# A change to a kernel

A Trainium2 kernel in Tile. Each change is traced through the code before it is run; then its result is given, and at the end why.

## The inputs

From the reference program:

~~~python
D_MODEL = 1024
BATCH = 1
SEQ = 512
DEPTH = 2
GRID_W = 64
CTX_LEN = 256
N_MIXERS = 2
N_ATTN_LAYERS = (DEPTH + N_MIXERS - 1) // N_MIXERS
N_RET_LAYERS = DEPTH // N_MIXERS
HEAD_DIM = 64
N_HEADS = D_MODEL // HEAD_DIM
N_KV_HEADS = N_HEADS // 4
GQA_GROUP = N_HEADS // N_KV_HEADS
WINDOW = 128
ATTN_BLOCK = 128
ATTN_PROJ = (N_HEADS + 2 * N_KV_HEADS) * HEAD_DIM
RET_HEADS = D_MODEL // 256
RET_QK_DIM = D_MODEL // RET_HEADS
RET_V_DIM = 2 * D_MODEL // RET_HEADS
RET_VWIDTH = 2 * D_MODEL
RET_CHUNK = 128
RET_PROJ = 2 * D_MODEL + 2 * RET_VWIDTH
D_FF = -(-8 * D_MODEL // (3 * 256)) * 256
ROPE_BASE = 10000.0
EPS = 1e-6
NEG_INF = -1e30
kernel_name = 'hybrid_swa_sink_retention_dit'
_drawn_inputs = setup_inputs
def setup_inputs(seed: int = 0) -> dict:
    key = jax.random.key(seed)
    ks = jax.random.split(key, 19)
    f32 = jnp.float32
    def nrm(k, shape, scale):
        return jax.random.normal(k, shape, f32) * scale
    gamma = 1.0 - 2.0 ** (-5.0 - np.arange(RET_HEADS))
    decay_init = jnp.asarray(np.log(gamma / (1.0 - gamma)), dtype=f32)
    return {
        'x': nrm(ks[0], (BATCH, SEQ, D_MODEL), 1.0),
        'c': nrm(ks[1], (BATCH, D_MODEL), 1.0),
        'ctx': nrm(ks[2], (BATCH, CTX_LEN, D_MODEL), 1.0),
        'c_ctx': nrm(ks[3], (D_MODEL,), 1.0),
        'ada_w': nrm(ks[4], (DEPTH, D_MODEL, 6 * D_MODEL), 0.5 * D_MODEL ** -0.5),
        'ada_b': nrm(ks[5], (DEPTH, 6 * D_MODEL), 0.02),
        'norm1_g': 1.0 + nrm(ks[6], (DEPTH, D_MODEL), 0.02),
        'norm2_g': 1.0 + nrm(ks[7], (DEPTH, D_MODEL), 0.02),
        'ffn_w_in': nrm(ks[8], (DEPTH, D_MODEL, 2 * D_FF), D_MODEL ** -0.5),
        'ffn_w_out': nrm(ks[9], (DEPTH, D_FF, D_MODEL), D_FF ** -0.5),
        'attn_w_qkv': nrm(ks[10], (N_ATTN_LAYERS, D_MODEL, ATTN_PROJ), D_MODEL ** -0.5),
        'attn_q_norm': 1.0 + nrm(ks[11], (N_ATTN_LAYERS, HEAD_DIM), 0.02),
        'attn_k_norm': 1.0 + nrm(ks[12], (N_ATTN_LAYERS, HEAD_DIM), 0.02),
        'attn_sink': nrm(ks[13], (N_ATTN_LAYERS, N_HEADS), 0.5),
        'attn_w_o': nrm(ks[14], (N_ATTN_LAYERS, N_HEADS * HEAD_DIM, D_MODEL), (N_HEADS * HEAD_DIM) ** -0.5),
        'ret_w_qkvg': nrm(ks[15], (N_RET_LAYERS, D_MODEL, RET_PROJ), D_MODEL ** -0.5),
        'ret_decay_logit': decay_init[None, None, :] + nrm(ks[16], (N_RET_LAYERS, 2, RET_HEADS), 0.01),
        'ret_gn_g': 1.0 + nrm(ks[17], (N_RET_LAYERS, RET_VWIDTH), 0.02),
        'ret_w_o': nrm(ks[18], (N_RET_LAYERS, RET_VWIDTH, D_MODEL), RET_VWIDTH ** -0.5),
    }
def setup_inputs(seed=0):
    import zlib
    import numpy as np
    out = dict(_drawn_inputs(seed))
    spreads = {}
    factors = {'norm1_g': 7.681,
     'norm2_g': 6.412,
     'attn_q_norm': 8.0,
     'attn_k_norm': 8.0,
     'attn_sink': 8.0,
     'ret_gn_g': 8.0}
    for name, (base, spread) in spreads.items():
        noise = np.random.default_rng([zlib.crc32(name.encode()), seed]).standard_normal(out[name].shape)
        drawn = base * np.exp(spread * noise) if base else spread * noise
        out[name] = jnp.asarray(drawn.astype(out[name].dtype))
    for name, factor in factors.items():
        out[name] = (out[name] * factor).astype(out[name].dtype)
    return out
~~~

## The kernel

This version passes the check below. Parts that the changes do not touch are left out, as marked.

~~~python
import math
from contextlib import ExitStack
import concourse.bass as bass
import concourse.tile as tile
from concourse import mybir
from concourse._compat import with_exitstack
F32 = mybir.dt.float32
F32R = mybir.dt.float32r
BF16 = mybir.dt.bfloat16
AF = mybir.ActivationFunctionType
ALU = mybir.AluOpType
P = 128
D = 1024
KT = D // P
SX = 512
SC = 256
HD = 64
NH = 16
NKV = 4
# ... lines 20 to 25 stand in the diff
WO_ADA = [(0, d) for d in range(8)]
SPLIT_AT = (2, 4)
HALVES = (slice(0, 256), slice(256, 512))
C_ADAB = 0
# ... lines 30 to 37 left out
N_SMALL = C_C + 16
NM = 7
# ... lines 40 to 46 stand in the diff
    NTOK = (SX, SC)
    grid = ctx.enter_context(tc.tile_pool(name="grid", bufs=1, side="right"))
    nc.vector.memset(grid.tile([P, 56], F32, name="off_grid"), 0.0)
    cp = ctx.enter_context(tc.tile_pool(name="cp", bufs=1, reuse_waits="tile"))
    rp = ctx.enter_context(tc.tile_pool(name="rp", bufs=1, reuse_waits="tile"))
    psJ = ctx.enter_context(tc.tile_pool(name="psJ", bufs=1, reuse_waits="tile", space=PSUM))
    def T(pool, cols, tag, bufs, dt=F32):
        return pool.tile([P, cols], dt, tag=tag, bufs=bufs, name=tag)
    def pj(n=512):
        return T(psJ, 512, "pj", 2)[:, :n]
# ... lines 57 to 60 left out
    ones = cp.tile([P, P], F32, name="ones_sb")
    nc.gpsimd.memset(ones, 1.0)
    eps = sm_t[:, C_EPS:C_EPS + 1]
# ... lines 64 to 69 stand in the diff
    nc.vector.tensor_scalar(qk_gain[:, 0:1], sm_t[:, C_QG:C_QG + 1], -0.25, None, op0=mult)
    nc.vector.tensor_scalar(qk_gain[:, 1:2], sm_t[:, C_KG:C_KG + 1], -2.0, None, op0=mult)
    nsink = cp.tile([P, NH], F32, name="nsink")
# ... lines 73 to 75 left out
    def after(ins, others):
        for o in others:
            tc.add_manual_dep(ins.ins, o.ins.name, order, reason="table set turn")
    def ln_exp_turn():
        pre = nc.scalar.preload_act_table_set("natural_log_exp_and_others")
        after(pre, turn["silu"])
        turn.update(pre=pre, lnexp=[], silu=[])
    def lnexp(*args, **kw):
        ins = nc.scalar.activation(*args, **kw)
# ... lines 85 to 88 left out
        ins = nc.scalar.activation(out_, in_, AF.Silu)
        after(ins, turn["silu"][:1] or turn["lnexp"])
        turn["silu"].append(ins)
    def fold_gain(l, s, which, d0=0, d1=8):
        g0 = (2 * l + which) * 8
        nc.vector.scalar_tensor_tensor(acol[l, s, which][:, d0:d1], mods[l, s][:, 3 * which + 1, d0:d1], 1.0,
                                       gm2[:, g0 + d0:g0 + d1], add, mult)
    wpos, wsel, ring = [0], [0], []
    def w_raw(pool=None, bufs=2):
        raw = T(pool or rp, 1024, "wraw", bufs)
        nc.sync.dma_start(raw, wst[wpos[0]])
        wpos[0] += 1
        return raw
    def w_parts(pool, own=2):
        bufs = own
        if ring:
            pool, bufs = ring[wsel[0] % len(ring)], 2
        elif wsel[0] % (2 + own) < 2:
            pool, bufs = rp, 2
        wsel[0] += 1
        return T(pool, 1024, "whi", bufs, F32R), T(pool, 1024, "wlo", bufs, F32R)
    def next_w(pool, own=2, raw=None, behind=(), late=()):
        raw = raw or w_raw()
        w = w_parts(pool, own)
        after(split(raw, *w, behind), late)
        return w
    def mm3(o, w, x, first, last):
        whi, wlo = w
        xhi, xlo = x
        nc.tensor.matmul(o, whi, xhi, start=first, stop=False)
        nc.tensor.matmul(o, wlo, xhi, start=False, stop=False)
        return nc.tensor.matmul(o, whi, xlo, start=False, stop=last)
# ... lines 121 to 123 left out
    def project_pair(ws, hs, os, between=None, at=2):
# ... lines 125 to 129 left out
    def split(t, hi, lo, behind=()):
        after(nc.scalar.copy(hi, t), behind)
        return nc.vector.tensor_tensor(lo, t, hi, op=sub)
    def load_stream(s, engines=(nc.sync, nc.sync)):
        res = []
# ... lines 135 to 148 left out
    def t_sq(n):
        return T(rp, 512, "sq", 2)[:, :n]
    def t_hn(n):
        return T(rp, 512, "hn", 2)[:, :n]
    def t_y(s):
        return T(rp, NTOK[s], f"y{s}", 1)
    def neg_half_rstd(y, z, tot, count, behind=()):
        after(lnexp(y, tot, AF.Ln, scale=1.0 / count, bias=eps), behind)
        lnexp(y, y, AF.Exp, scale=-0.5)
        ins = nc.scalar.activation(z, y, AF.Square, scale=0.5 / math.sqrt(count))
# ... lines 159 to 161 left out
    ssq = [None, None]
    def add_square(s, k, t, c=slice(None), eng=nc.vector, tmp=t_sq, fresh=True):
        if k == 0:
            if fresh:
                ssq[s] = t_y(s)
            return nc.scalar.activation(ssq[s][:, c], t[:, c], AF.Square)
        sq = tmp(NTOK[s])[:, c]
        ins = nc.scalar.activation(sq, t[:, c], AF.Square)
        eng.tensor_tensor(ssq[s][:, c], ssq[s][:, c], sq, op=add)
        return ins
    def rms(s, c=slice(None), bank=pj, behind=()):
        y = ssq[s][:, c]
        n = y.shape[1]
        tot = bank()[:, :n]
        after(nc.tensor.matmul(tot, ones, y, start=True, stop=True), behind)
        return neg_half_rstd(y, t_sq(n), tot, D)
    hpool = [None, None]
    def t_h(s):
        return T(hpool[s] or hpool[0], 512, ("h", "hc")[s], (16, 8)[s], F32R)
    def off_grid(pool, cols):
        nc.gpsimd.memset(T(pool, cols, "off%d" % cols, 1), 0.0)
    def h_tiles(s):
        hi = t_h(s)
# ... lines 185 to 187 left out
    def modulate(l, s, which, k, res, h, c=slice(None), t=None, behind=()):
# ... lines 189 to 192 left out
        hi, lo = h[0][:, c], h[1][:, c]
        b = mods[l, s][:, 3 * which, k:k + 1]
        nc.scalar.activation(hi, t, AF.Identity, bias=b)
# ... lines 196 to 202 left out
    def gated_add(s, l, part, d, o, res):
        return nc.vector.scalar_tensor_tensor(res[d], o, mods[l, s][:, part, d:d + 1], res[d], mult, add)
    def cond_rows(pool):
        cr = T(pool, 2048, "crow", 1)
        nc.sync.dma_start(cr, crow.broadcast_to([P, 2048]))
        for i in range(2):
            silu(cr[:, i * 1024:(i + 1) * 1024], cr[:, i * 1024:(i + 1) * 1024])
        return cr
    def ada_tile(l, part, d, streams, cr, behind, room):
        j = part * 8 + d
        w, res = T(room, 1024, "adaw", 1 if l else 3), []
# ... lines 214 to 221 left out
    A = ExitStack()
    psA = A.enter_context(tc.tile_pool(name="psA", bufs=1, reuse_waits="tile", space=PSUM))
    hpool[0] = A.enter_context(tc.tile_pool(name="hA", bufs=1, reuse_waits="tile", side="right"))
# ... lines 225 to 242 left out
    def ada_unit(u, w, bank=pT, ccol=ccol):
        part, d0 = u // 2, u % 2 * 4
# ... lines 245 to 249 left out
        rows = t_sq(P)
# ... lines 251 to 274 left out
        rows = t_sq(256)
# ... lines 276 to 281 left out
        bias = sm_t[:, C_ADAB:C_ADAB + 16].rearrange("p (f d) -> p f d", f=2)[:, :, 2 * q:2 * q + 2]
# ... lines 283 to 290 left out
    akv = AK.enter_context(tc.tile_pool(name="akv", bufs=1, reuse_waits="tile"))
    psS = ExitStack()
    ps_v = psS.enter_context(tc.tile_pool(name="psS", bufs=1, reuse_waits="tile", space=PSUM))
    St = ExitStack()
    st_p = St.enter_context(tc.tile_pool(name="st", bufs=1, reuse_waits="tile"))
    h = [[], []]
    raw = []
# ... lines 298 to 335 left out
    def squares0(s, ks=range(KT)):
# ... lines 337 to 342 left out
        rms(s, bank=pT)
    def hidden0(s, *ks, between=()):
        y, ts = ssq[s], []
# ... lines 346 to 359 left out
        ks = (2 * q, 2 * q + 1)
        turns = [(j, i, k) for k in ks for j in range(2) for i in range(2)] + [(j, 2, k) for j in range(2) for k in ks]
# ... lines 362 to 369 left out
        first = None
# ... lines 371 to 443 left out
        for i, (hi, lo) in enumerate(q0_rows):
# ... lines 445 to 460 left out
    ap = At.enter_context(tc.tile_pool(name="ap", bufs=1, reuse_waits="tile"))
    kx, kc = {}, {}
    off_grid(ap, 16)
    def key_parts(e, src, tag="k", bufs=8):
# ... lines 465 to 469 left out
        src = src[64 * e:64 * e + 64, :]
# ... lines 471 to 477 left out
    def make_q(j, rows=None):
# ... lines 479 to 567 left out
    psA2 = At.enter_context(tc.tile_pool(name="psA2", bufs=1, reuse_waits="tile", space=PSUM))
# ... lines 569 to 572 left out
    class Block:
# ... lines 574 to 636 left out
        def output(self):
# ... lines 638 to 640 left out
            for i, r in enumerate(self.factors if self.plain else ()):
                e, c = i % 2, slice(i // 2 * P, i // 2 * P + P)
                ins = nc.tensor.matmul(factor[64 * e:64 * e + 64, c], r.broadcast_to([P, 64]), ident, start=True, stop=True)
                tc.add_manual_dep(ins.ins, self.last.ins.name, run_dep, reason="value products in one run")
# ... lines 645 to 647 left out
            for ki, (t, tt) in enumerate(zip(self.keys, self.tt)):
                vg = vt[t][:, g * HD:(g + 1) * HD]
                f, l = ki == 0, ki == len(self.keys) - 1
                for e in range(2):
                    ins = nc.tensor.matmul(O[64 * e:64 * e + 64, :], vg, tt[:, 256 * e:256 * e + 256], start=f, stop=l)
                    if f:
                        tc.add_manual_dep(ins.ins, self.last.ins.name, run_dep, reason="value products in one run")
# ... lines 655 to 682 left out
    def splits_o(g, s, bp):
        def head(e):
            def go(behind):
                src = o_raw[g, s, bp][:, e * 256:e * 256 + 256]
                if o_t[s][2 * g + e] is None:
                    o_t[s][2 * g + e] = h_tiles(s)
                hi, lo = o_t[s][2 * g + e]
                cs = slice(bp * 256, bp * 256 + 256)
# ... lines 691 to 696 stand in the diff
    key_factor(2)
    for e in range(2):
# ... lines 699 to 701 left out
    t1 = cp.tile([P, 8], F32, name="lg_t1")
    t2 = cp.tile([P, 8], F32, name="lg_t2")
    t3 = cp.tile([P, 8], F32, name="lg_t3")
    after(nc.scalar.activation(t1, dec, AF.Abs), [turn["pre"], mask_end])
    lnexp(t1, t1, AF.Exp, scale=-1.0)
    nc.vector.tensor_scalar(t2, t1, 2.0, None, op0=add)
    nc.vector.reciprocal(t2, t2)
    nc.vector.tensor_tensor(t1, t1, t2, op=mult)
    nc.vector.tensor_tensor(t2, t1, t1, op=mult)
# ... lines 711 to 715 left out
    nc.vector.tensor_scalar(t1, dec, 0.0, None, op0=ALU.min)
# ... lines 717 to 727 left out
        ins = gated_add(1, 0, 2, d, o, cres)
# ... lines 729 to 732 left out
    late = [context[0], latent[0], context[1], latent[1], latent[2], latent[3]]
    parts_o = [p for sb in ((0, 0, 0), (0, 1, 0), (1, 1, 0), (2, 1, 0), (0, 0, 1), (1, 0, 0), (1, 0, 1),
                            (2, 0, 0), (2, 0, 1)) for p in splits_o(*sb)]
    PARTS_AT = {(2, 4): 2, (2, 5): 3, (3, 0): 3, (3, 1): 2, (3, 2): 2, (3, 3): 2, (3, 4): 2, (3, 5): 2}
    for g in range(NKV):
# ... lines 738 to 743 stand in the diff
                    piece()
            if (g, i) >= SPLIT_AT:
                first = len(parts_o) == 18
                for _ in range(PARTS_AT[g, i]):
                    parts_o.pop(0)([copy])
                if first:
                    wo0 = wpos[0]
                    cres = load_stream(1)
# ... lines 752 to 756 left out
    xr = load_stream(0)
    At.close()
    AK.close()
# ... lines 760 to 766 stand in the diff
    wsel[0] = 2
    ada_wo = [(part, d) for part in (3, 4) for d in range(4, KT)]
    for d4 in range(0, KT, 4):
        wpos[0] = wo0 + max(d4, 2)
        w = [next_w(wo_p) if d > 1 else wo_w[d] for d in range(d4, d4 + 4)]
        if d4 == 0:
            cr = cond_rows(wo_p)
# ... lines 774 to 788 left out
    def product(o, a, b, c0, first):
        for k in range(4):
            ws = slice(c0 + k * P, c0 + (k + 1) * P)
            (whi, wlo), (xhi, xlo) = (t[:, ws] for t in b), a(k)
            for i, (p, r) in enumerate(((whi, xhi), (wlo, xhi), (whi, xlo))):
                nc.tensor.matmul(o, p, r, start=first and k + i == 0, stop=k == 3 and i == 2,
                                 skip_group_check=not first)
    def quarter_sums(g, u, behind=(), later=()):
        l_, r_ = slice(0, 512), slice(512, 1024)
# ... lines 798 to 803 left out
    F = ExitStack()
    psF = F.enter_context(tc.tile_pool(name="psF", bufs=1, reuse_waits="tile", space=PSUM))
    Q = ExitStack()
    hq = Q.enter_context(tc.tile_pool(name="hq", bufs=1, reuse_waits="tile", side="right"))
    fp = F.enter_context(tc.tile_pool(name="fp", bufs=1, reuse_waits="tile"))
# ... lines 809 to 816 stand in the diff
        h1 = THIRDS[0]
        for k in range(KT):
            t, b, (hi, lo) = tm[k], mods[0, 0][:, 3, k:k + 1], A[k, 0]
            nc.vector.scalar_tensor_tensor(t[:, 0:SX], xr[k], acol[0, 0, 1][:, k:k + 1], ssq[0], mult, mult)
            ins = nc.scalar.activation(hi, t[:, h1], AF.Identity, bias=b)
            end = nc.vector.scalar_tensor_tensor(lo, t[:, h1], b, hi, add, sub)
# ... lines 823 to 825 left out
        rms(1, behind=behind)
# ... lines 827 to 837 left out
    park = T(fp, 2048, "crow", 1)
    def token_sums():
        h1, h2 = THIRDS
        for k in range(4):
# ... lines 842 to 851 stand in the diff
    def last_sum():
        for k in range(4):
            S[4, k] = parts(quarter())
            split(park[:, k * 384:(k + 1) * 384], *S[4, k])
# ... lines 856 to 873 stand in the diff
        return o
    def gate_half(w, i):
        t = t_hn(384)
# ... lines 877 to 889 stand in the diff
            t = t_sq(384)
            silu(t, X)
            finish_half(a, i, t, Y)
            if i == 0:
# ... lines 894 to 926 stand in the diff
        nc.vector.tensor_tensor(c11, c11, X, op=add)
# ... lines 928 to 989 stand in the diff
            more = T(fp, 2048, "crow", 1)
            w += [more[:, i * 512:(i + 1) * 512] for i in range(4)]
        for k in range(KT):
            nc.sync.dma_start(w[k], adaN[u, k // 2][:, k % 2 * 512:k % 2 * 512 + 512])
# ... lines 994 to 1044 stand in the diff
    qw = R.enter_context(tc.tile_pool(name="qw", bufs=1, reuse_waits="tile"))
    qa = R.enter_context(tc.tile_pool(name="qa", bufs=1, reuse_waits="tile"))
    qp = R.enter_context(tc.tile_pool(name="qp", bufs=1, reuse_waits="tile"))
    W4 = lambda n: T(psR, 512, n, 2)
# ... lines 1049 to 1058 stand in the diff
        nc.sync.dma_start(raw, wst[i])
        return raw
    def add_chunk(raw, i):
        nc.gpsimd.dma_start(raw, wst[i], accum_op=add)
    def split_chunk(raw, behind=()):
# ... lines 1064 to 1070 stand in the diff
        def of(n):
            if isinstance(n, int):
                return lambda k: [a[:, HALVES[n % 2 if n < 3 else n == 3]] for a in sums[2 * k + (n in (2, 3))]]
            return lambda k: first(4 * (n[1] == "2") + k, int(n[0]) - 1)
        return of
    def token_sums(hm, part, sh2, sums, behind=(), ops=(add, sub)):
        q1, q2 = HALVES
        shift = mods[1, 0][:, part]
        plus, minus = ops
        nc.vector.tensor_tensor(sh2[:, 0:4], shift[:, 0:4], shift[:, 4:8], op=plus)
        for k in range(4):
            t1, t2 = hm[k], hm[k + 4]
# ... lines 1083 to 1086 left out
            nc.vector.scalar_tensor_tensor(t2[:, q1], t2[:, q1], shift[:, k + 4:k + 5], t1[:, q1], add, minus)
            other_sums.append((t2, *sums[2 * k]))
        return mid
# ... lines 1090 to 1110 stand in the diff
        neg_half_rstd(ssq[1], t_sq(SC), ctx_sum[0], D, behind)
        h, last = norm_mod(1, 1, 0, cres)
        h_ctx.extend(h)
        return last
    def context_half(i):
        return lambda k: h_ctx[4 * i + k]
    def product_q(o, a, w, first):
        for k in range(4):
            xhi, xlo = a(k)
            for e in range(2):
                ws = slice(k * 256 + e * P, k * 256 + e * P + P)
# ... lines 1122 to 1125 left out
    def product_v(os, a, w, first, tiles=(0, 1), by_k=False):
# ... lines 1127 to 1134 left out
    def rope_pair(o, cos1, sin1, behind=()):
        res = []
# ... lines 1137 to 1145 left out
    def strips(hd, behind=()):
# ... lines 1147 to 1158 left out
        sums = []
# ... lines 1160 to 1173 left out
    def values_first(w, by_k=False):
        Y = [W4("Z"), W4("Z")]
        ins = product_v(Y, quarter_of("11"), w, True, by_k=by_k)
        vt = [T(rp, 512, "res", 12) for _ in range(4)]
        for t in range(2):
            nc.scalar.copy(vt[t], Y[t])
        return w, Y, vt, ins
    def context_values(w):
# ... lines 1182 to 1193 stand in the diff
        def other_values():
            b21 = [split_chunk(chunk(bv + i)) for i in (2, 3)]
            Xv = [W4("X"), W4("X")]
# ... lines 1197 to 1212 left out
        Y, X, kc = W4("Y"), W4("X"), W4("X")
# ... lines 1214 to 1238 left out
        w1 = split_chunk(r11)
        first = [] if hd else [last_split[0]]
        for ins in later:
# ... lines 1242 to 1288 left out
        gate = [T(qa, 512, "gate", 4) for _ in range(4)]
# ... lines 1290 to 1343 left out
        w1 = []
# ... lines 1345 to 1350 left out
        last = hd == RH - 1
# ... lines 1352 to 1365 left out
        lnexp(r, var, AF.Ln, bias=eps)
# ... lines 1367 to 1381 left out
        tps, turns = [], []
# ... lines 1383 to 1435 left out
        hM, hW, hX = (ctx.enter_context(tc.tile_pool(name=n, bufs=1, reuse_waits="tile", side="right"))
                      for n in ("hM", "hW", "hX"))
        ahead = []
        def first_weights(room, behind=()):
# ... lines 1440 to 1446 left out
        hm = [T(hM, 512, "hm", 8) for _ in range(KT)]
# ... lines 1448 to 1452 left out
        def second_norm(k, c, behind=()):
# ... lines 1454 to 1478 left out
        norm_end.append(rms(0, HALVES[0], behind=behind))
# ... lines 1480 to 1482 left out
    F = ExitStack()
    psF = F.enter_context(tc.tile_pool(name="psF", bufs=1, reuse_waits="tile", space=PSUM))
    fa = F.enter_context(tc.tile_pool(name="fa", bufs=1, reuse_waits="tile"))
    fp = F.enter_context(tc.tile_pool(name="fp", bufs=1, reuse_waits="tile"))
    ring += [rp, rp, hW, hW, fp, fp]
    wsel[0] = 4
# ... lines 1489 to 1492 left out
    def new_act():
        return T(fa, 512, "ax", 10, F32R), T(fa, 512, "ax", 10, F32R)
# ... lines 1495 to 1499 left out
        first_mult.append(nc.vector.tensor_tensor(t, t, uo, op=mult))
        first_end.append(split(t, *act))
        return act
    def first_two():
        banks = [(T(psF, 512, "X", 2), T(psF, 512, "Y", 2)) for _ in range(2)]
        for i in (1, 0):
            c = HALVES[i]
            for f, (go, uo) in enumerate(banks):
                project_pair(ahead[2 * f:2 * f + 2], half(i), (go[:, c], uo[:, c]), second_half if i > f else None, 5)
        return [finish(*b) for b in banks]
    def plain(w):
        go, uo = T(psF, 512, "X", 2), T(psF, 512, "Y", 2)
        for i, c in enumerate(HALVES):
            project(w[0], half(i), go[:, c])
            project(w[1], half(i), uo[:, c])
        return finish(go, uo)
    def seven(late=()):
# ... lines 1517 to 1525 left out
        X, Y, Z = (T(psF, 512, n, 2)[:, 0:SC] for n in "XYZ")
        t, up = t_hn(SX), t_sq(SX)
# ... lines 1528 to 1545 left out
        nc.vector.tensor_tensor(t, t, up, op=mult)
# ... lines 1547 to 1549 left out
    pending, copies, late = [], [], ()
    def act_parts(behind=()):
        ends = []
# ... lines 1553 to 1558 left out
    def output(acts, final):
        gsz = len(acts)
        nd = 1024 // (gsz * P)
        w, adds = [], []
        for d in range(KT):
            while len(w) * nd <= d:
                w.append(next_w(fp, 4, behind=ends if final and len(w) > 1 else copies[len(w):len(w) + 1]))
            wd = w[d // nd]
            o = pj()
            for k in range(gsz):
                c0 = k * nd * P + (d % nd) * P
                mm3(o, (wd[0][:, c0:c0 + P], wd[1][:, c0:c0 + P]), acts[k], k == 0, k == gsz - 1)
            ins = gated_add(0, 1, 5, d, o, xr)
            adds.append(ins)
            if len(first_adds) < 2:
                first_adds.append(ins)
                after(first_mult[2], [ins])
            if final:
                nc.sync.dma_start(out[:, d, :], xr[d])
        return adds[3:4]
    first = first_two()
    f, prev = 0, None
    for gsz in FFN_GROUPS:
        acts = []
# ... lines 1583 to 1594 left out
        prev = acts
    ends = act_parts()
# ... lines 1597 to 1600 left out
def _weight_stream(np, qkv, wo0, ffn_in, ffn_out, qkvg, wo1):
# ... lines 1602 to 1615 left out
    def ffn(w_in, w_out):
        def output(f0, gsz):
            nd = 1024 // (gsz * P)
            rows = w_out[f0 * P:(f0 + gsz) * P].reshape(gsz, P, D).transpose(1, 0, 2)
            for i in range(D // (nd * P)):
                ch.append(rows[:, :, i * nd * P:(i + 1) * nd * P].reshape(P, 1024))
        f0, prev = 0, None
        for gsz in FFN_GROUPS:
            for f in range(f0, f0 + gsz):
                ch.append(_cols(w_in, 128 * f, 128))
                ch.append(_cols(w_in, DFF + 128 * f, 128))
                if f == f0 and prev is not None:
                    output(*prev)
# ... lines 1629 to 1635 stand in the diff
        q = qkvg[:, 256 * hd:256 * hd + 256][:, perm].reshape(2, 4, P, 256).transpose(0, 2, 1, 3)
        ch += [k[0].reshape(P, 1024), k[1].reshape(P, 1024), q[0].reshape(P, 1024), q[1].reshape(P, 1024)]
# ... lines 1638 to 1640 left out
        rows = wo1[512 * hd:512 * hd + 512].reshape(4, P, D).transpose(1, 0, 2)
        for i in range(4):
# ... lines 1643 to 1648 stand in the diff
    pos = np.arange(SX)
    ar = ((pos // 64).astype(np.float32)[:, None] * inv).astype(np.float64)
# ... lines 1651 to 1653 left out
def _tables(np):
    f = np.float32
    consts = np.zeros((P, 256), f)
# ... lines 1657 to 1665 left out
    masks = np.concatenate([mz, mz, ml, mz, mr, mz, mz], 1).astype(f)
    cr, sr, cc, sc = _angles(np, 64)
    cos = np.concatenate([cr, cr, cc, cc], 1).T
    sin = np.concatenate([-sr, sr, -sc, sc], 1).T
    tabs0 = np.stack([np.concatenate([cos, cos]), np.concatenate([sin, sin])], 1)
    cr, sr, cc, sc = _angles(np, 256)
    tabs1 = np.stack([np.concatenate([cr, cc], 1).T, np.concatenate([sr, sc], 1).T], 1)
# ... lines 1673 to 1675 left out
    jtab = np.concatenate([j, np.maximum(dlt, 0), np.maximum(-dlt, 0),
                           (dlt >= 0).astype(f), (dlt <= 0).astype(f)], 1).astype(f)
    return consts, masks, np.ascontiguousarray(tabs0), np.ascontiguousarray(tabs1), jtab
def _layout(np, x, c, ctx, c_ctx, ada_w, ada_b, norm1_g, norm2_g, ffn_w_in, ffn_w_out, attn_w_qkv,
            attn_q_norm, attn_k_norm, attn_sink, attn_w_o, ret_w_qkvg, ret_decay_logit, ret_gn_g, ret_w_o):
    f = np.float32
    xT = np.ascontiguousarray(x[0].T.reshape(KT, P, SX).transpose(1, 0, 2))
    cT = np.ascontiguousarray(ctx[0].T.reshape(KT, P, SC).transpose(1, 0, 2))
    crow = np.concatenate([c[0], c_ctx])[None]
    small = np.zeros((P, N_SMALL), f)
# ... lines 1686 to 1696 left out
    consts, masks, tabs0, tabs1, jtab = _tables(np)
    adaN = np.ascontiguousarray(ada_w[0].reshape(4, 2, P, 12, 512).transpose(3, 0, 2, 1, 4).reshape(12, 4, P, D))
    adaQ = np.ascontiguousarray(ada_w[0, :, :2048].reshape(2, 4, P, 2, 4, 256).transpose(4, 3, 0, 2, 1, 5)
# ... lines 1700 to 1707 stand in the diff
    from concourse.bass_utils import run_bass_kernel_spmd
    nc = bacc.Bacc("TRN2", target_bir_lowering=False, num_devices=1)
    arrs = _layout(np, **{k: np.asarray(v) for k, v in inputs.items()})
    arrays, args = {}, []
    for name, a in arrs.items():
        arrays[f"in_{name}_dram"] = a
        args.append(nc.dram_tensor(f"in_{name}_dram", a.shape, mybir.dt.from_np(a.dtype),
                                   kind="ExternalInput").ap())
# ... lines 1716 to 1721 left out
~~~

## The check

Each version is built for the chip and then run in the instruction-level simulator with its race detector on. The run must end, and the outputs must be finite and agree with the reference within bounds. A version can fail by a data race, a semaphore race, a deadlock, NaN or inf, wrong values, a read of memory that it has not written, or a refusal by the build. The simulator fills memory that was never written with NaN and refuses most reads of bytes that still belong to an earlier tile. Tile gives a tile its slot at its first write; tiles of one tag take their slots in the order in which the code first writes them, while other ready work may be reordered; a deadlock over slots is found when the kernel is built.

## Change 1, to the kernel above

~~~diff
--- before.py
+++ after.py
@@ -20,6 +20,11 @@
 DFF = 2816
 FT = DFF // P
 FFN_GROUPS = (2, 4, 4, 4, 4, 4)
+PAIRS = FT // 2
+TURN = [p + PAIRS * j for p in range(PAIRS) for j in range(2)]
+GU_BATCH, GU_BATCHES = 5, 4
+ROW = 8192
+FO_BATCHES = (6, 5)
 RH = 4
 EPS = 1e-6
 UNITS = (4, 5, 8, 6)
@@ -40,7 +45,7 @@
 PRB = 9
 TTB = 8
 @with_exitstack
-def dit_kernel(ctx, tc, xT, cT, crow, small, consts, masks, tabs0, tabs1, jtab, adaQ, adaN, adaT, wst, out):
+def dit_kernel(ctx, tc, xT, cT, crow, small, consts, masks, tabs0, tabs1, jtab, adaQ, adaN, adaT, wst, wgu, wfo, out):
     nc = tc.nc
     mult, add, sub = ALU.mult, ALU.add, ALU.subtract
     PSUM = bass.MemoryType.PSUM
@@ -64,6 +69,7 @@
     mods = {(l, s): cp.tile([P, 6, 8], F32, name=f"mod{l}{s}") for l in range(2) for s in range(2)}
     acol = {(l, s, w): cp.tile([P, 8], F32, name=f"acol{l}{s}{w}")
             for l, s, w in ((0, 0, 0), (0, 1, 0), (0, 0, 1), (0, 1, 1), (1, 0, 0), (1, 1, 0), (1, 0, 1))}
+    ngate = cp.tile([P, 2, 8], F32, name="ngate")
     gm2 = cp.tile([P, 32], F32, name="gm2")
     nc.vector.tensor_scalar(gm2, sm_t[:, C_G:C_G + 32], -2.0, None, op0=mult)
     qk_gain = cp.tile([P, 2], F32, name="qk_gain")
@@ -691,6 +697,35 @@
                 split(src, hi[:, cs], lo[:, cs], behind)
             return go
         return [head(0), head(1)]
+    dp = ctx.enter_context(tc.tile_pool(name="dp", bufs=1, space=bass.MemoryType.DRAM))
+    flat = lambda t: t.rearrange("a p n -> (a p n)").rearrange("(x y) -> x y", y=2048)
+    gu_sum = [dp.tile([2, GU_BATCH, P, 512], F32, name=f"gu_sum{b}") for b in range(GU_BATCHES)]
+    fo_sum = [dp.tile([4, n, P, 512], F32, name=f"fo_sum{b}") for b, n in enumerate(FO_BATCHES)]
+    def sum_copy(dst, src, behind):
+        after(nc.sync.dma_start(flat(dst), flat(src)), [behind])
+    def sum_add(dst, src, behind):
+        after(nc.gpsimd.dma_start(flat(dst), flat(src), accum_op=add, max_dma_last_dim=ROW), [behind])
+    def gu_steps(b):
+        rows = slice(2 + b * GU_BATCH, 2 + (b + 1) * GU_BATCH)
+        t = gu_sum[b]
+        return [lambda a: sum_copy(t[0], wgu[0, rows], a), lambda a: sum_copy(t[1], wgu[2, rows], a),
+                lambda a: sum_add(t[0], wgu[2, rows], a), lambda a: sum_add(t[1], wgu[3, rows], a)]
+    def fo_steps(b):
+        rows = slice(sum(FO_BATCHES[:b]), sum(FO_BATCHES[:b + 1]))
+        t = fo_sum[b]
+        return [lambda a: sum_copy(t[3], wfo[0, rows], a), lambda a: sum_copy(t[2], wfo[2, rows], a),
+                lambda a: sum_add(t[3], wfo[2, rows], a), lambda a: sum_add(t[2], wfo[3, rows], a),
+                lambda a: sum_copy(t[0], t[3], a), lambda a: sum_add(t[0], wfo[3, rows], a),
+                lambda a: sum_copy(t[1], t[0], a), lambda a: sum_add(t[1], wfo[1, rows], a)]
+    sum_turns = {}
+    def spread(steps, turns):
+        for st, n in zip(steps, turns):
+            sum_turns.setdefault(n, []).append(st)
+    spread(gu_steps(0), (1, 2, 4, 5))
+    spread(gu_steps(1), (5, 6, 8, 9))
+    spread(gu_steps(2), (9, 10, 12, 13))
+    spread(gu_steps(3), (13, 14, 16, 17))
+    spread(fo_steps(0), (3, 7, 11, 15, 17, 19, 21, 23))
     for piece in make_q(1):
         piece()
     rope_key(kn[2])
@@ -738,6 +773,8 @@
         final = g == NKV - 1
         for i, (s, b) in enumerate((latent + context, latent + context, mixed, late)[g]):
             copy = attend(g, s, b)
+            for st in sum_turns.get(6 * g + i, ()):
+                st(copy)
             first_copy = first_copy if i else copy
             if not final and i in (1, 3):
                 for piece in make_q(2 * g + 2 + i // 3):
@@ -760,7 +797,6 @@
     PLAIN = 2
     WIDE = SX + SC
     THIRDS = (slice(0, 384), slice(384, WIDE))
-    ACT = 1600
     E = ExitStack()
     ep = E.enter_context(tc.tile_pool(name="ep", bufs=1, reuse_waits="tile"))
     wo_p = A.enter_context(tc.tile_pool(name="wo", bufs=1, reuse_waits="tile"))
@@ -809,8 +845,8 @@
     quarter = lambda: T(hq, 768, "aq", 20, F32R)
     parts = lambda t: (t[:, 0:384], t[:, 384:768])
     bank = lambda n: T(psF, 512, n, 2)[:, 0:384]
-    fp32 = [T(ep, ACT, "act", 5) for _ in range(4)]
-    tm = [fp32[k % 4][:, k // 4 * WIDE:(k // 4 + 1) * WIDE] for k in range(KT)]
+    op_t = lambda: T(ep, WIDE, "op", 10)
+    tm = [op_t() for _ in range(KT)]
     A = {(k, 0): parts(T(ep, 768, "aq", 8, F32R)) for k in range(KT)}
     A.update({(k, 1): parts(quarter()) for k in range(KT)})
     def latent_shape():
@@ -842,10 +878,10 @@
             t1, t2 = tm[k], tm[k + 4]
             for j in (k, k + 4):
                 nc.scalar.activation(tm[j][:, h1], tm[j][:, h1], AF.Identity, bias=mods[0, 0][:, 3, j:j + 1])
-            nc.vector.tensor_tensor(t2[:, h2], t1[:, h2], t2[:, h2], op=add)
+            nc.vector.tensor_tensor(t2[:, h2], t1[:, h2], t2[:, h2], op=sub)
             nc.vector.tensor_tensor(t1[:, h2], t1[:, h1], t1[:, h2], op=sub)
             nc.vector.tensor_tensor(t1[:, h1], t2[:, h2], t1[:, h1], op=sub)
-            nc.vector.tensor_tensor(park[:, k * 384:(k + 1) * 384], t2[:, h1], t1[:, h1], op=sub)
+            nc.vector.tensor_tensor(park[:, k * 384:(k + 1) * 384], t2[:, h1], t1[:, h1], op=add)
             for n, t in ((1, t2[:, h2]), (3, t1[:, h2]), (2, t1[:, h1])):
                 S[n, k] = parts(quarter())
                 split(t, *S[n, k])
@@ -856,18 +892,27 @@
     S = {}
     operand = {"11": lambda k: A[k, 0], "12": lambda k: A[k + 4, 0], "22": lambda k: A[k + 4, 1],
                **{n: (lambda k, n=n: S[n, k]) for n in (1, 2, 3, 4)}}
-    def new_act():
-        a = T(ep, ACT, "act", 5, F32R)
-        c0 = 2 * SX + 48 * (made[0] > 0)
-        made[0] = (made[0] + 1) % made[1]
-        return (a[:, 0:SX], a[:, SX:2 * SX]), (a[:, c0:c0 + SC], a[:, c0 + SC:c0 + 2 * SC])
-    made = [0, 0]
+    pairs, saved = [], [dp.tile([7, 2, P, 384], F32, name=f"saved{m}") for m in range(PAIRS // 2 + 1)]
+    def new_act(j):
+        if j == 0:
+            pairs.append((op_t(), op_t()))
+        return [t[:, j * 384:(j + 1) * 384] for t in pairs[-1]]
     def finish_half(a, i, t, up):
-        nc.vector.tensor_tensor(t, t, up, op=mult)
-        if i == 0:
-            return split(t, *(p[:, 0:384] for p in a[0]))
-        split(t[:, 0:P], *(p[:, 384:SX] for p in a[0]))
-        return split(t[:, P:384], *a[1])
+        return nc.vector.tensor_tensor(a[i], t, up, op=mult)
+    def pair_sums():
+        k = len(pairs) - 1
+        a, b = pairs[-1]
+        h1, h2 = THIRDS
+        c, d = op_t(), op_t()
+        nc.vector.tensor_tensor(b[:, h1], b[:, h1], b[:, h2], op=sub)
+        nc.vector.tensor_tensor(c[:, h1], b[:, h1], a[:, h1], op=sub)
+        nc.vector.scalar_tensor_tensor(d[:, h1], c[:, h1], -1.0, b[:, h2], mult, sub)
+        end = nc.vector.tensor_tensor(c[:, h2], a[:, h2], c[:, h1], op=add)
+        for i, t in enumerate((a, b, c)):
+            nc.gpsimd.dma_start(saved[k // 2][2 * i:2 * i + 2, k % 2].rearrange("a p n -> p a n"),
+                                t.rearrange("p (a n) -> p a n", a=2))
+        nc.gpsimd.dma_start(saved[k // 2][6, k % 2], d[:, h1])
+        return end
     def project_half(w, i, tag):
         o = bank(tag)
         project(w, [A[k, i] for k in range(KT)], o)
@@ -877,13 +922,13 @@
         silu(t, project_half(w, i, "X"))
         return t
     def plain(w, ts=()):
-        a = new_act()
+        a = new_act(1)
         ts = [*ts, *(gate_half(w[0], i) for i in range(len(ts), 2))]
         for i in range(2):
             finish_half(a, i, ts[i], project_half(w[1], i, "Y"))
-        return a
+        pair_sums()
     def first_two(w, w1):
-        a, ts = new_act(), []
+        a, ts = new_act(0), []
         for i in range(2):
             X, Y = bank("X"), bank("Y")
             project_pair(w, [A[k, i] for k in range(KT)], (X, Y), None if i else context_shape)
@@ -894,33 +939,43 @@
                 for shift in context_shifts:
                     after(shift, turn["silu"][-1:])
                 ts.append(gate_half(w1[0], 0))
-        return a, plain(w1, ts)
+        plain(w1, ts)
     def raw_turn():
         raws[0] += 1
-        return w_raw(None if raws[0] % 3 else fp, 2 if raws[0] % 3 else 1)
+        return T(rp if raws[0] % 3 else fp, 1024, "wraw", 2 if raws[0] % 3 else 1)
+    two = lambda t, n=2: t[:, 0:512 * n].rearrange("p (a n) -> p a n", a=n)
+    rows_of = lambda src: src.rearrange("a p n -> p a n")
+    def whole(i, pos):
+        raw = T(rp, 1024, "wraw", 2)
+        nc.sync.dma_start(two(raw), rows_of(wgu[2 * i:2 * i + 2, pos]))
+        return raw
     def ada_next(behind):
         if ada_q:
             ada_tile(*ada_q.pop(0), cr, [behind], fp)
-    def seven():
+    def seven(pos):
         g, u = raw_turn(), raw_turn()
+        t1 = op_t()[:, 0:512]
+        sums = gu_sum[(pos - 2) // GU_BATCH][:, (pos - 2) % GU_BATCH]
+        nc.sync.dma_start(two(g), rows_of(wgu[0:2, pos]))
+        nc.sync.dma_start(t1, sums[0])
+        nc.sync.dma_start(u[:, 512:1024], wgu[3, pos])
+        nc.sync.dma_start(u[:, 0:512], sums[1])
         l_, r_ = slice(0, 512), slice(512, 1024)
         b11 = w_parts(fp, 1)
         split(g, *b11)
-        t1 = T(fp, 512, "bhi", 1, F32R), T(fp, 512, "blo", 1, F32R)
-        nc.vector.tensor_tensor(g[:, l_], u[:, l_], g[:, l_], op=sub)
-        split(g[:, l_], *t1)
-        nc.vector.tensor_tensor(g[:, l_], u[:, r_], g[:, l_], op=sub)
-        nc.vector.tensor_tensor(g[:, r_], g[:, r_], g[:, l_], op=sub)
+        w1 = T(fp, 512, "bhi", 1, F32R), T(fp, 512, "blo", 1, F32R)
+        split(t1, *w1)
+        nc.vector.tensor_tensor(g[:, l_], t1, u[:, r_], op=add)
+        nc.vector.tensor_tensor(g[:, r_], g[:, r_], g[:, l_], op=add)
         b24 = w_parts(fp, 1)
         half = split(g, *b24)
-        nc.vector.tensor_tensor(u[:, l_], u[:, r_], u[:, l_], op=sub)
         b3 = w_parts(fp, 1)
         split(u, *b3)
         if cr:
             ada_next(half)
         X, Y, Z = bank("X"), bank("Y"), bank("Z")
         c11, c12, c22, c21 = t_hn(384), t_hn(384), t_sq(384), t_sq(384)
-        a = new_act()
+        a = new_act(pos % 2)
         product(Y, operand["11"], b11, 0, True)
         nc.scalar.copy(c11, Y)
         product(X, operand["12"], b11, 512, True)
@@ -928,62 +983,81 @@
         silu(c11, c11)
         product(Y, operand[2], b24, 0, False)
         nc.scalar.copy(c12, Y)
-        product(Z, operand[1], t1, 0, True)
+        product(Z, operand[1], w1, 0, True)
         nc.scalar.copy(c21, Z)
         product(Y, operand[3], b3, 0, False)
         nc.scalar.copy(c22, Y)
-        nc.vector.tensor_tensor(c22, c22, c21, op=add)
+        nc.vector.tensor_tensor(c22, c21, c22, op=sub)
         product(Z, operand[4], b3, 512, False)
-        nc.vector.tensor_tensor(c12, c12, Z, op=add)
+        nc.vector.tensor_tensor(c12, Z, c12, op=sub)
         finish_half(a, 0, c11, c12)
         product(Y, operand["22"], b24, 512, False)
         silu(c21, Y)
-        return a, finish_half(a, 1, c21, c22)
+        end = finish_half(a, 1, c21, c22)
+        return pair_sums() if pos % 2 else end
     streams = ((0, xr), (1, cres))
-    ctx_sum = []
-    def square_and_stats(s, d, t):
-        if s == 0:
-            add_square(s, d, t)
-            return
-        if d == 1:
-            ln_exp_turn()
-            rms(0)
-            ctx_sum.append(pj(SC))
-        for k in ((d - 2,) if 1 < d < KT - 1 else range(KT - 3, KT) if d == KT - 1 else ()):
-            sq = t_sq(SC)
-            nc.scalar.activation(sq, cres[k], AF.Square)
-            nc.tensor.matmul(ctx_sum[0], ones, sq, start=k == 0, stop=k == KT - 1, skip_group_check=True)
-    def spare_w(late=()):
-        raw, w = w_raw(), (T(fp, 1024, "wraw", 1, F32R), T(fp, 1024, "adaw", 1, F32R))
+    def spare_w(raw, late=()):
+        w = T(fp, 1024, "wraw", 1, F32R), T(fp, 1024, "adaw", 1, F32R)
         after(split(raw, *w), late)
         return w
-    def output(acts, final):
-        gsz = len(acts)
-        nd = 1024 // (gsz * P)
-        w = []
-        def one(s, res, d):
-            while len(w) * nd <= d:
-                w.append(spare_w() if final and len(w) == 2 else next_w(fp, 1, raw_turn()))
-            wd = w[d // nd]
-            o = bank("X" if final else "Z")[:, 0:SC] if s else pj()
-            for k in range(gsz):
-                c0 = k * nd * P + (d % nd) * P
-                mm3(o, (wd[0][:, c0:c0 + P], wd[1][:, c0:c0 + P]),
-                    acts[k][s], k == 0, k == gsz - 1)
-            ins = gated_add(s, 0, 5, d, o, res)
-            if cr and not final and s == 0 and d % 2:
-                ada_next(ins)
-            if final:
-                square_and_stats(s, d, res[d])
-        if final:
-            for st in streams:
-                for d in range(KT):
-                    one(*st, d)
+    T0, T1 = THIRDS
+    def fo_weights(kind, m, n):
+        raw = raw_turn()
+        if kind < 4:
+            src = wfo[kind, 2 * m:2 * m + n]
         else:
-            for d0 in range(0, KT, 2):
-                for st in streams:
-                    for d in (d0, d0 + 1):
-                        one(*st, d)
+            b = int(2 * m >= FO_BATCHES[0])
+            k0 = 2 * m - b * FO_BATCHES[0]
+            src = fo_sum[b][kind - 4, k0:k0 + n]
+        nc.sync.dma_start(two(raw, n), rows_of(src))
+        w = w_parts(fp, 1)
+        split(raw[:, 0:512 * n], *(t[:, 0:512 * n] for t in w))
+        return w
+    def fo_tokens(i, m, n):
+        raw = op_t()
+        nc.sync.dma_start(raw[:, 0:384 * n].rearrange("p (a n) -> p a n", a=n), rows_of(saved[m][i, 0:n]))
+        x = T(ep, WIDE, "aq", 8, F32R), T(ep, WIDE, "aq", 8, F32R)
+        split(raw[:, 0:384 * n], *(t[:, 0:384 * n] for t in x))
+        return x
+    def fo_product(o, i, kind, first, per_step=()):
+        for m in range((PAIRS + 1) // 2):
+            n = min(2, PAIRS - 2 * m)
+            x, w = fo_tokens(i, m, n), fo_weights(kind, m, n)
+            for j in range(n):
+                xs = [t[:, j * 384:(j + 1) * 384] for t in x]
+                for d in range(4):
+                    ws = slice(j * 512 + d * P, j * 512 + (d + 1) * P)
+                    for e, (p, r) in enumerate(((w[0], xs[0]), (w[1], xs[0]), (w[0], xs[1]))):
+                        ins = nc.tensor.matmul(o[d], p[:, ws], r, start=first and 2 * m + j + e == 0,
+                                               stop=2 * m + j == PAIRS - 1 and e == 2, skip_group_check=True)
+            for go in per_step[m:m + 1]:
+                go(ins)
+    def fo_add(o, d0, half, minus=False):
+        ends = []
+        for d in range(d0, d0 + 4):
+            for s, c, n in (((0, T0, 0),) if half == 0 else ((1, slice(0, SC), P), (0, slice(384, SX), 0))):
+                t = streams[s][1][d][:, c]
+                g = ngate[:, s, d:d + 1] if minus else mods[0, s][:, 5, d:d + 1]
+                src = o[d - d0][:, n:n + t.shape[1]]
+                ends.append(nc.vector.scalar_tensor_tensor(t, src, g, t, mult, add))
+        return ends
+    squares = [0, 0]
+    def add_squares(c, ds):
+        for d in ds:
+            new = squares[c == T0] == 0
+            squares[c == T0] = 1
+            cols = T0 if c == T0 else slice(384, SX)
+            if new:
+                nc.scalar.activation(ssq[0][:, cols], xr[d][:, cols], AF.Square)
+            else:
+                sq = t_sq(SX)[:, cols]
+                nc.scalar.activation(sq, xr[d][:, cols], AF.Square)
+                nc.vector.tensor_tensor(ssq[0][:, cols], ssq[0][:, cols], sq, op=add)
+    def context_squares(ds, first, last):
+        for d in ds:
+            sq = t_sq(SC)
+            nc.scalar.activation(sq, cres[d], AF.Square)
+            nc.tensor.matmul(ctx_sum[0], ones, sq, start=d == first, stop=d == last, skip_group_check=True)
     def unit(u):
         w = [T(hq, 768, "aq", 20)[:, 0:512] for _ in range(KT - 4 * (u == 11))]
         if u == 11:
@@ -994,51 +1068,88 @@
         return ada_unit(u, w, pj, columns)
     ada_both = [(1, part, d, (0, 1)) for part in (0, 1) for d in range(KT)]
     ada_one = [(1, part, d, (0,)) for part in (2, 3, 4, 5) for d in range(KT)]
-    ada_q = [t for i, both in enumerate(ada_both) for t in (both, *ada_one[2 * i:2 * i + 2])]
+    ada_q = [t for pair in zip(ada_both, ada_one) for t in pair] + ada_one[16:]
     wsel[0] = 0
     raws = [0]
-    made[:] = 0, FFN_GROUPS[0]
     cr = None
     last_shape, shape_end = latent_shape()
-    first = first_two([next_w(fp, 1), next_w(fp, 1)], [next_w(fp, 1, late=[shape_end]), spare_w([shape_end])])
+    first_two([next_w(fp, 1, whole(0, 0)), next_w(fp, 1, whole(1, 0))],
+              [next_w(fp, 1, whole(0, 1), late=[shape_end]), spare_w(whole(1, 1), [shape_end])])
     columns = cond_columns(hq)
     cond_silu(columns)
     ends = [unit(10), unit(11)]
     token_sums()
-    f, prev = 0, None
-    for gsz in FFN_GROUPS:
-        acts = []
-        made[:] = 0, gsz
-        for i in range(gsz):
-            if f < PLAIN:
-                acts.append(first[f])
-                if f == 1:
-                    ends.pop(0)()
-            else:
-                if f == PLAIN:
-                    last_sum()
-                a, end = seven()
-                acts.append(a)
-                if f == PLAIN:
-                    ends.pop(0)()
-                if f == 4:
-                    cr = cond_rows(fp)
-                if f > 3 and (i or f == 6):
-                    ada_next(end)
-            if i == 0 and prev is not None:
-                output(prev, False)
-            f += 1
-        prev = acts
-    assert not ada_q
+    ends.pop(0)()
+    for pos in range(2, FT):
+        if pos == 2:
+            last_sum()
+        end = seven(pos)
+        if pos == 2:
+            ends.pop(0)()
+            for s in range(2):
+                nc.vector.tensor_scalar(ngate[:, s], mods[0, s][:, 5], -1.0, None, op0=mult)
+        if pos == 4:
+            cr = cond_rows(fp)
+        if pos > 3 and pos % 6 != 5:
+            ada_next(end)
     Q.close()
     H = ExitStack()
     hpool[0] = H.enter_context(tc.tile_pool(name="hR", bufs=1, reuse_waits="tile", side="right"))
-    wsel[0] = 0
-    output(prev, True)
+    fo_y = [bank("Y"), bank("Y"), bank("Z"), bank("Z")]
+    fo_z = lambda: [bank("X"), bank("X"), pj(384), pj(384)]
+    ada_steps = [ada_next] * 3
+    fo_product(fo_y, 0, 0, True, ada_steps)
+    fo_add(fo_y, 0, 0)
+    z = fo_z()
+    fo_product(z, 1, 1, True, ada_steps)
+    fo_add(z, 0, 0)
+    fo_product(fo_y, 4, 4, False, ada_steps)
+    fo_add(fo_y, 4, 0, True)
+    z = fo_z()
+    fo_product(z, 2, 7, True, ada_steps + ada_steps[:1])
+    fo_add(z, 4, 1)
+    fo_product(fo_y, 6, 6, False, ada_steps)
+    assert not ada_q
+    fo_add(fo_y, 4, 1, True)
+    fo_add(fo_y, 0, 1)
+    fo_product(z, 5, 3, False)
+    fo_add(z, 4, 0)
+    h_rest = [(T(hpool[0], 512, "aq", 11, F32R), T(hpool[0], 512, "aq", 11, F32R)) for _ in range(4)]
+    h_first = [T(hpool[0], 512, "aq", 11, F32R) for _ in range(3)]
+    off_grid(hpool[0], 16)
+    h_first.insert(0, T(hpool[0], 512, "aq0", 1, F32R))
+    hm = [T(hpool[0], 512, "qk", 8) for _ in range(KT)]
+    def first_quarters(k, half):
+        if k < 4:
+            return h_first[k][:, 0:SC], h_first[k][:, SC:2 * SC]
+        return [a[:, HALVES[half]] for a in h_rest[k - 4]]
+    def latent_norm(half, ks, behind=()):
+        b, y, c = mods[1, 0], ssq[0], HALVES[half]
+        for k in ks:
+            t = hm[k][:, c]
+            after(nc.vector.scalar_tensor_tensor(t, xr[k][:, c], acol[1, 0, 0][:, k:k + 1], y[:, c], mult, mult), behind)
+            if k > 3 or half == 0:
+                hi, lo = first_quarters(k, half)
+                nc.scalar.activation(hi, t, AF.Identity, bias=b[:, 0, k:k + 1])
+                nc.vector.scalar_tensor_tensor(lo, t, b[:, 0, k:k + 1], hi, add, sub)
+    y = [bank("Y"), bank("Y"), bank("Z"), bank("Z")]
+    fo_product(y, 3, 5, True)
+    for l, s, w in ((1, 0, 0), (1, 1, 0), (1, 0, 1)):
+        fold_gain(l, s, w)
+    ln_exp_turn()
+    ssq[0] = t_y(0)
+    add_squares(T0, range(KT))
+    rms(0, HALVES[0])
+    latent_norm(0, range(KT))
+    add_squares(T1, range(4, KT))
+    ctx_sum = [pj(SC)]
+    context_squares(range(4, KT), 4, 3)
+    fo_add(y, 0, 1)
+    context_squares(range(4), 4, 3)
+    add_squares(T1, range(4))
+    rms(0, HALVES[1])
     F.close()
     E.close()
-    for l, s, w in ((1, 0, 0), (1, 1, 0), (1, 0, 1)):
-        fold_gain(l, s, w)
     R = ExitStack()
     hS = H.enter_context(tc.tile_pool(name="hS", bufs=1, reuse_waits="tile", side="right"))
     psR = R.enter_context(tc.tile_pool(name="psR", bufs=1, reuse_waits="tile", space=PSUM))
@@ -1049,10 +1160,6 @@
     hpool[1] = qp
     off_grid(qp, 48)
     h_sum = [(T(hS, 512, "sA", 16, F32R), T(hS, 512, "sA", 16, F32R)) for _ in range(KT)]
-    h_rest = [(T(hpool[0], 512, "aq", 11, F32R), T(hpool[0], 512, "aq", 11, F32R)) for _ in range(4)]
-    h_first = [T(hpool[0], 512, "aq", 11, F32R) for _ in range(3)]
-    off_grid(hpool[0], 16)
-    h_first.insert(0, T(hpool[0], 512, "aq0", 1, F32R))
     chunk_base = wpos[0]
     def chunk(i, own=False):
         raw = T(qw, 1024, "wx", 4) if own else T(rp, 1024, "wraw", 2)
@@ -1064,7 +1171,7 @@
         w = w_parts(hpool[0])
         last_split[0] = split(raw, *w, behind)
         return w
-    last_split, rope_end, rope_sum, hm, other_sums = [None], [None], [None], [], []
+    last_split, rope_end, rope_sum, other_sums = [None], [None], [None], []
     def t_qk(dt=F32R):
         return T(hpool[0], 512, "qk", 8, dt)
     def operands(first, sums):
@@ -1090,21 +1197,7 @@
     def other_parts():
         while other_sums:
             split(*other_sums.pop(0))
-    def first_quarters(k, half):
-        if k < 4:
-            return h_first[k][:, 0:SC], h_first[k][:, SC:2 * SC]
-        return [a[:, HALVES[half]] for a in h_rest[k - 4]]
     quarter_of = operands(first_quarters, h_sum)
-    def latent_norm(ks, behind=()):
-        b, y = mods[1, 0], ssq[0]
-        for k in ks:
-            hm.append(t_qk(F32))
-            t = hm[k]
-            after(nc.vector.scalar_tensor_tensor(t, xr[k], acol[1, 0, 0][:, k:k + 1], y, mult, mult), behind)
-            c = HALVES[0] if k < 4 else slice(0, SX)
-            hi, lo = first_quarters(k, 0) if k < 4 else h_rest[k - 4]
-            nc.scalar.activation(hi, t[:, c], AF.Identity, bias=b[:, 0, k:k + 1])
-            nc.vector.scalar_tensor_tensor(lo, t[:, c], b[:, 0, k:k + 1], hi, add, sub)
     h_ctx = []
     def context_norm(behind):
         ssq[1] = t_y(1)
@@ -1182,12 +1275,11 @@
         c = [pj(), pj()]
         product_v(c, context_half(0), w, True)
         return c
-    latent_norm(range(2))
     wsel[0] = 2
     b11 = first_weights_v(0)
-    latent_norm(range(2, KT), [last_split[0]])
     b11, Yv, vt, ins = values_first(b11, True)
-    normed = context_norm([ins])
+    normed = context_norm([])
+    latent_norm(1, range(KT))
     for hd in range(RH):
         bq = chunk_base + 16 * hd
         bv, bg = bq + 4, bq + 8
@@ -1629,7 +1721,6 @@
             prev = (f0, gsz)
             f0 += gsz
         output(*prev)
-    ffn(ffn_in[0], ffn_out[0])
     perm = np.concatenate([np.arange(0, 64), np.arange(128, 192), np.arange(64, 128), np.arange(192, 256)])
     for hd in range(RH):
         k = qkvg[:, 1024 + 256 * hd:1280 + 256 * hd][:, perm].reshape(2, 4, P, 256).transpose(0, 2, 1, 3)
@@ -1643,6 +1734,12 @@
             ch.append(rows[:, :, 256 * i:256 * i + 256].reshape(P, 1024))
     ffn(ffn_in[1], ffn_out[1])
     return np.ascontiguousarray(np.stack(ch))
+def _quarters(np, w_in, w_out):
+    gate, up = (w_in[:, i * DFF:(i + 1) * DFF].reshape(2, 4, P, FT, P).transpose(0, 3, 2, 1, 4).reshape(2, FT, P, 512)
+                for i in range(2))
+    wgu = np.ascontiguousarray(np.concatenate([gate, up])[:, TURN])
+    wfo = w_out.reshape(2, PAIRS, P, 2, 512).transpose(3, 0, 1, 2, 4).reshape(4, PAIRS, P, 512)
+    return wgu, np.ascontiguousarray(wfo)
 def _angles(np, head_dim):
     ax = head_dim // 2
     inv = (np.float32(10000.0) ** (-np.arange(0, ax, 2, dtype=np.float32) / np.float32(ax))).astype(np.float32)
@@ -1700,8 +1797,9 @@
                                 .reshape(4, 2, 2, P, D))
     adaT = np.ascontiguousarray(ada_w.transpose(0, 2, 1).reshape(2, 48, P, D))
     wst = _weight_stream(np, attn_w_qkv[0], attn_w_o[0], ffn_w_in, ffn_w_out, ret_w_qkvg[0], ret_w_o[0])
+    wgu, wfo = _quarters(np, ffn_w_in[0], ffn_w_out[0])
     return dict(xT=xT, cT=cT, crow=crow, small=small, consts=consts, masks=masks, tabs0=tabs0, tabs1=tabs1,
-                jtab=jtab, adaQ=adaQ, adaN=adaN, adaT=adaT, wst=wst)
+                jtab=jtab, adaQ=adaQ, adaN=adaN, adaT=adaT, wst=wst, wgu=wgu, wfo=wfo)
 def kernel(**inputs):
     import numpy as np
     import concourse.bacc as bacc
~~~

### Trace

1. Hunks in order.
 - Constants: `PAIRS` = 11, `TURN`, `GU_BATCH, GU_BATCHES = 5, 4`, `FO_BATCHES = (6, 5)`.
 - Signature: adds `wgu`, `wfo`. `ngate` is a [P,2,8] tile in `cp`.
 - DRAM pool `dp`: `gu_sum` (4 tiles), `fo_sum` (2 tiles), step lists, `sum_turns`, five `spread` calls.
 - Attention loop: runs `sum_turns[6*g+i]`.
 - FFN 0: `act` tag replaced by `op` (10 slots of 768 columns), signs in `token_sums`, `saved` DRAM tiles, `pair_sums`, `seven(pos)`.
 - Output: `fo_product`, `fo_add`, squares, `latent_norm` by halves, `h_rest`/`h_first`/`hm` moved earlier.
 - Layer 1 start: `latent_norm(1, ...)`, `context_norm([])`.
 - Host: the stream drops `ffn(ffn_in[0], ...)`; `_quarters` adds `wgu`, `wfo`.

2. Host layout. `reshape(2, 4, P, FT, P).transpose(0, 3, 2, 1, 4)` gives (K half, tile, p, 4*128). After concatenation, index 0 is B11, 1 is B21, 2 is B12, 3 is B22 (gate is column 1, up is column 2). `TURN` is 0, 11, 1, 12, ..., 10, 21, so positions 2p and 2p+1 are feature tiles p and p+11. `wfo` by `transpose(3, 0, 1, 2, 4)` has the same index order with 11 rows. Consistent with the readers.

3. Do the changed signs still make a product in `seven`? The operands are S1 = A21-A22, S3 = A11-A21, S2 = S1-A11, S4 = A12+S2. The weights are `sums[0]` = B11+B12 = T1, `sums[1]` = B12+B22 = T3, `g` left = T1+B22 = T2, `g` right = B21+T2 = T4.
 - c12 = S1·T1 + S4·B22 - (A11·B11 + S2·T2) = A11·B12 + A12·B22.
 - Final Y = A11·B11 + S2·T2 + S3·T3 + A22·T4 = A21·B11 + A22·B21.
 - c22 = S1·T1 - (A11·B11 + S2·T2 + S3·T3) = A21·B12 + A22·B22.

 The read of `c21` in `op=sub` stands before `silu(c21, Y)`. The algebra holds.

4. `pair_sums`: a = [A11|A12], b = [A21|A22]. b left becomes S1, c left S1-A11 = S2, d = -S2-A22 = A11-A21 = S3, c right A12+S2 = S4. Saved indices: 0 A11, 1 A12, 2 S1, 3 A22, 4 S2, 5 S4, 6 S3. For k = 0 it writes `saved[0][.., 0]`, for k = 5 `saved[2][.., 1]`, for k = 10 `saved[5][.., 0]`. `fo_tokens(i, 5, 1)` reads only row 0 of the second axis. Every token byte read has a writer.

5. Output products: (0,0), (1,1), (4,4), (2,7), (6,6), (5,3), (3,5). By `fo_steps`, t[3] = T1, t[2] = T3, t[0] = T2, t[1] = T4, and `fo_sum[b][kind - 4, ...]` maps 4 to T2, 5 to T4, 6 to T3, 7 to T1. So the pairs are A11·B11, A12·B21, S2·T2, S1·T1, S3·T3, S4·B22, A22·T4, and the `fo_add` calls place them with the same signs as step 3. In `fo_add`, half 1 has latent columns 384:512 at offset 0 and context at offset `P`. Correct as intended.

6. Who writes `gu_sum`? `spread(gu_steps(0) ...)` to `gu_steps(3)`: b = 0 covers positions 2..6, b = 1 7..11, b = 2 12..16, b = 3 17..21. Each has four steps and four turns. `seven(2)` reads `gu_sum[0][:, 0]`, `seven(11)` reads `gu_sum[1][:, 4]`, `seven(21)` reads `gu_sum[3][:, 4]`. All written. Turns run 0..23, because each of the four groups has six entries; the largest key used is 23, so none is dropped. The view is 5*128*512/2048 = 160 rows of 2048, a whole number; for six tiles it is 192.

 The accumulate adds read and rewrite DRAM. The Trainium skill's DMA page warns that an accumulating DMA must wait for an earlier DMA on the same bytes. Here both go through one `dp` tile, whose accesses Tile tracks.

7. Who writes `fo_sum`? There are two tiles, `for b, n in enumerate(FO_BATCHES)`: `fo_sum[0]` [4,6,P,512] and `fo_sum[1]` [4,5,P,512]. The writers are the lambdas of `fo_steps(b)`. The only call is `spread(fo_steps(0), (3, 7, 11, 15, 17, 19, 21, 23))`: eight steps, eight turns, all on `fo_sum[0]`. The next line is the existing `for piece in make_q(1):`. `fo_steps` is a new name, so every call of it must be an added line; no other added line names it, and no added line writes `fo_sum` otherwise.

 Is `fo_sum[1]` read? `fo_product` loops m = 0..5. In `fo_weights`, `b = int(2 * m >= FO_BATCHES[0])`:
 - m = 0: 0 >= 6 is false, b = 0, k0 = 0.
 - m = 2: 4 >= 6 is false, b = 0, k0 = 4, rows 4..5, the last of `fo_sum[0]`.
 - m = 3: 6 >= 6, b = 1, k0 = 0, n = 2: `fo_sum[1][kind - 4, 0:2]`.
 - m = 5: b = 1, k0 = 4, n = 1.

 This is met for kinds 4, 7, 6 and 5. The first is `fo_product(fo_y, 4, 4, False, ada_steps)` at m = 3: `nc.sync.dma_start(two(raw, n), rows_of(src))` loads a tile that has no write at all. Nothing writes this one, so its bytes would be the NaN fill. No schedule can supply the missing sum. Kinds 0, 1 and 3 take `wfo` directly and are unaffected.

8. Remaining places: could slots of `op` lock first? `tm` takes 8, the first pair 2, then `pair_sums` inside `first_two` asks for `c` and `d`, slots 11 and 12 of 10. These need two of the `tm` tiles released, and their last accesses are in `token_sums`, written later in the code. `token_sums` writes `tm`, `park` and `quarter()` tiles, and uses neither `c` nor `d`. The `aq` slots hold 8 for `A`, then 12 for the two units, then 12 for `S` after the units' tiles go; the units do not need `op`. Ready later work may pass the waiting write, so no cycle shows in the printed lines, though lines 245 to 290 are partly left out.

9. `ada_q` holds 16 + 32 = 48. Calls: positions 4..21 except 5, 11, 17 give 15; inside `seven` with `cr` set, positions 5..21 give 17; the products give 3+3+3+4+3 = 16. The total is 48, so `assert not ada_q` holds.

10. Space: `op` is 10 * 3072 = 30720 bytes per partition, against 5 * 6400 = 32000 for `act`; `ngate` adds 64. The pool shrinks. `ngate` is written at pos 2, before its first reader, `fo_add(..., True)`. Context sums start at d = 4 and stop at d = 3, matching the calls `range(4, KT)`, then `range(4)`.

11. Weighing. The certain fault is step 7: the second batch of output weight sums is read four times and never produced. The slot question of step 8 is only possible and shows no cycle. The forecast is a read of never-written memory at the load of `fo_sum[1]`, met at the third output product; NaN in the outputs would be its downstream form if the load itself were let through.

Verdict before the run: it reads memory that it has not written, or goes out of bounds (chance of passing: 3 in 100).

### Result

The version produced NaN or inf.

~~~text
NonfiniteError: fo_sum1_1180 has 131072 nan elements, 100%
~~~

## Trying a fix

Step 7 found this fault. `fo_sum1_1180` is `fo_sum[1]`, and 131072 elements are 2 * 128 * 512, a two-row load as at m = 3. The repair must schedule `fo_steps(1)` so that all four sums exist before the output products read them.

~~~diff
--- before.py
+++ after.py
@@ -727,4 +727,5 @@
     spread(gu_steps(3), (13, 14, 16, 17))
     spread(fo_steps(0), (3, 7, 11, 15, 17, 19, 21, 23))
+    spread(fo_steps(1), (10, 12, 14, 16, 18, 20, 22, 23))
     for piece in make_q(1):
         piece()
~~~

All eight steps now have turns within 0..23, in the order of their definition, so the five rows of each of the four sums are written before any read. The views hold 160 rows of 2048, as for `gu_sum`. No SBUF tile is added. Tile tracks the copy and the add on one DRAM tile. The remaining risk is a wrong value or race that the NaN hid. Chance of passing: 88 in 100.

The patched version passed the check.

The run confirms that eight added steps give `fo_sum[1]` its four sums before the output products read it, and that the `op` slots do not deadlock; the patched version was not run on a chip. The patch cures the fault. It gives up no part of the change: the new steps only join the attention turns, tied to `copy` as the others are. The choice of those turns over others is not proven.

## Why change 1 failed

The rule comes from the code and the stated fill: a scratch tile needs a writer before its first read, and a list of steps returned by `fo_steps(b)` writes nothing until `spread` gives it turns that a loop visits.

Before the change no such tile stood here: `output` loaded whole weight chunks that the host had laid out. A chip would be harmed too: by the code the four sums for five of the eleven row tiles would be leftover DRAM bytes (not run).

The trace in hindsight. The cause was right: step 7 decided it, finding the missing `fo_steps(1)` call and the read at m = 3. The form differed: the fill was caught as NaN at the load itself, while step 11 had put NaN second, in the outputs, as a "downstream form".

Step 11's "read four times" counts the products; each of the four loads it at m = 3, 4 and 5, which makes twelve loads. Step 8 is false in "then 12 for `S`": `token_sums` takes 12 and `last_sum` 4 more, 16.

Step 8's slot question rested partly on left-out lines; the patched version keeps those `op` allocations and builds, so there is no deadlock there. Step 6's "each of the four groups has six entries" rested on `latent`, `context` and `mixed`, whose definitions are not printed; only `late` shows its six entries. The products' algebra in steps 3 to 5 agrees with the passing result.

To carry over. When a change splits precomputed scratch data into batches, list each batch index that the readers can form and find for each one the call that fills it, since a helper defined for every batch may be called for only one.
